# A change to a kernel

A Trainium2 kernel in raw Bass. Each change is traced through the code before it is run; then its result is given, and at the end why.

## The inputs

From the reference program:

~~~python
D_MODEL = 2048
BATCH = 1
SEQ = 256
DEPTH = 1
EPS = 1e-6
NSA_HEAD_DIM = 128
NSA_HEADS = D_MODEL // 256
NSA_KV_GROUPS = 2
NSA_HPG = NSA_HEADS // NSA_KV_GROUPS
NSA_WIDTH = NSA_HEADS * NSA_HEAD_DIM
NSA_KV_WIDTH = NSA_KV_GROUPS * NSA_HEAD_DIM
CMP_BLOCK = 32
CMP_STRIDE = 16
SLC_BLOCK = 64
SLC_TOPK = 16
WINDOW = 512
Q_BLOCK = 128
SEL_BIG = 1e6
RWKV_HEAD_DIM = 64
RWKV_HEADS = D_MODEL // 128
RWKV_WIDTH = RWKV_HEADS * RWKV_HEAD_DIM
W_RANK = 64
A_RANK = 64
G_RANK = 160
LNX_EPS = 64e-5
NSA_COLS = NSA_WIDTH + 6 * NSA_KV_WIDTH + 3 * NSA_HEADS
RWKV_COLS = 3 * RWKV_WIDTH + W_RANK + A_RANK + G_RANK
IN_COLS = NSA_COLS + RWKV_COLS
MIX_WIDTH = NSA_WIDTH + RWKV_WIDTH
MEM_TOKENS = 256
MEM_HEADS = 4
MEM_HEAD_DIM = D_MODEL // MEM_HEADS
N_GROUPS = 4
EXPERTS_PER_GROUP = 8
N_EXPERTS = N_GROUPS * EXPERTS_PER_GROUP
TOP_K_INNER = 2
EXPERT_FF = 256
kernel_name = "hymba_nsa_rwkv7_hiermoe_layer"
~~~

The reference program's inputs, by name, type and shape:

~~~text
x: float32 [1, 256, 2048]
mem: float32 [1, 256, 2048]
ln1_g: float32 [1, 2048]
w_in: float32 [1, 2048, 5944]
cmp_pos_k: float32 [1, 32, 128]
cmp_w1_k: float32 [1, 4096, 128]
cmp_w2_k: float32 [1, 128, 128]
cmp_pos_v: float32 [1, 32, 128]
cmp_w1_v: float32 [1, 4096, 128]
cmp_w2_v: float32 [1, 128, 128]
nsa_norm_g: float32 [1, 1024]
rwkv_mu: float32 [1, 3360]
rwkv_w0: float32 [1, 1024]
rwkv_w_up: float32 [1, 64, 1024]
rwkv_a0: float32 [1, 1024]
rwkv_a_up: float32 [1, 64, 1024]
rwkv_g_up: float32 [1, 160, 1024]
rwkv_k_k: float32 [1, 1024]
rwkv_k_a: float32 [1, 1024]
rwkv_r_k: float32 [1, 16, 64]
rwkv_lnx_g: float32 [1, 1024]
rwkv_lnx_b: float32 [1, 1024]
w_out: float32 [1, 2048, 2048]
ln_mem_g: float32 [1, 2048]
ln2_g: float32 [1, 2048]
wq_mem: float32 [1, 2048, 2048]
wk_mem: float32 [1, 2048, 2048]
wv_mem: float32 [1, 2048, 2048]
wo_mem: float32 [1, 2048, 2048]
ln3_g: float32 [1, 2048]
router_group_w: float32 [1, 2048, 4]
router_group_b: float32 [1, 4]
router_expert_w: float32 [1, 2048, 32]
router_expert_b: float32 [1, 32]
moe_w_gate: float32 [1, 32, 2048, 256]
moe_w_up: float32 [1, 32, 2048, 256]
moe_w_down: float32 [1, 32, 256, 2048]
lnf_g: float32 [2048]
~~~

## The kernel

This version passes the check below. Parts that the changes do not touch are left out, as marked.

~~~python
from contextlib import ExitStack
import concourse.bass as bass
from concourse import mybir
F32 = mybir.dt.float32
F32R = mybir.dt.float32r
I32 = mybir.dt.int32
ALU = mybir.AluOpType
ACT = mybir.ActivationFunctionType
AX = mybir.AxisListType
P = 128
T, D = 256, 2048
NT = T // P
NC = D // P
# ... lines 14 to 26 left out
RW = 1024
MH, MHD = 4, 512
NGR, EPG, NE, FF = 4, 8, 32, 256
CAP = 64
# ... lines 31 to 33 left out
UC = 256
# ... lines 35 to 39 left out
class Progress:
    def __init__(self, sem, steps):
        self.sem, self.steps, self.n = sem, list(steps), 0
        self.value = {k: i + 1 for i, k in enumerate(self.steps)}
        assert len(self.value) == len(self.steps)
    def at(self, key):
        return self.sem, self.value[key]
    def mark(self, key):
        assert self.steps[self.n] == key, (self.steps[self.n], key)
        self.n += 1
        return self.sem, 1
def decoder_layer(nc, x_in, mem, ln1_g, w_in, cmp_pos_k, cmp_w1_k, cmp_w2_k, cmp_pos_v, cmp_w1_v,
# ... lines 52 to 56 left out
    with ctx:
        def sem(name):
            return ctx.enter_context(nc.semaphore(name))
        ARENA = 52992
        FIXED = 25280
        arenas = [ctx.enter_context(nc.sbuf_tensor("arena_fixed", [P, FIXED], F32)),
                  ctx.enter_context(nc.sbuf_tensor("arena_phases", [P, ARENA - FIXED], F32))]
# ... lines 64 to 70 left out
            def take(self, *dims):
                n = 1
                for d in dims:
                    n *= d
                assert self.at + n <= self.end, (self.at, n, self.end)
                k = int(self.at >= FIXED)
                assert k or self.at + n <= FIXED
                v = arenas[k][:, self.at - k * FIXED:self.at + n - k * FIXED]
                self.at += n
                if len(dims) == 1:
                    return v
                names = "abcde"[:len(dims)]
                kw = {c: d for c, d in zip(names[1:], dims[1:])}
                return v.rearrange(f"p ({' '.join(names)}) -> p {' '.join(names)}", **kw)
        UN = NC * UC
# ... lines 86 to 91 left out
        ident = fixed.take(P)
        bd64 = fixed.take(P)
        prm = fixed.take(2 * P)
        prm2 = fixed.take(25)
# ... lines 96 to 98 left out
        gates = fixed.take(2, 24)
# ... lines 100 to 118 left out
        gds = r1.take(2, T)
# ... lines 120 to 122 left out
        tA, tB, tC, tD, tE, tF, tG, tH, tI = (temps[:, i] for i in range(9))
# ... lines 124 to 135 left out
        X = r1.take(2, 2, 4, CH)
        AM = flat_view(tH, 2, 4, CH)
        Ps = flat_view(tE, 2, 4, CH)
        S = r1.take(2, 2, CH)
# ... lines 140 to 146 left out
        r1.at = piece_at[4] + 2 * PW
# ... lines 148 to 200 left out
        hs = over("entries_by_expert", start, NC, 2 * T, dtype=F32)
        r5 = Region(x_end, ARENA - UN)
        lnp, rb = r5.take(NC), r5.take(36)
        hs_pair = over("pair_entries", -(-r5.at // 8) * 8, NC, P, dtype=F32)
        rw, iota_e, not_before = r5.take(NC, 36), r5.take(2 * T), r5.take(P)
        ones, minus, lgT = r5.take(P), r5.take(P), r5.take(T)
        by_tile, upto, lg = r5.take(2, NE), r5.take(2, NE), r5.take(2, 36)
        rtmp, both_sums = r5.take(2, NE), r5.take(36)
        first_entry, last_entry, entry_sum = r5.take(2), r5.take(2), r5.take(2)
        r5.take(-(-(x_end + NC + 36) // 8) * 8 + NC * P - r5.at)
        r5.at = -(-r5.at // 8) * 8
# ... lines 212 to 223 left out
        G_all = over("entry_onehots", entries_end, NT, 2 * T)
# ... lines 225 to 238 left out
        lspl = [over(f"loop_split{i}", at, 2, HU) for i, at in
                enumerate((2 * UN, 3 * UN, ARENA - 2 * UN, ARENA - UN))]
# ... lines 241 to 243 left out
                          dtype=mybir.dt.bfloat16)
        iota_r = r5.take(CAP)
# ... lines 246 to 252 stand in the diff
        wtie = r5.take(EPG)
        osum = r5.take(2)
        ioti = small_i[:, 0:P]
        base_i = small_i[:, P // 2:P // 2 + NE]
        count_i = ctx.enter_context(nc.sbuf_tensor("visit_counts", [P, 4], I32))
# ... lines 258 to 261 left out
        c_ln1, c_lnm, c_ln2, c_nsa, c_w0, c_a0, c_kk, c_ka, c_rk, c_lg, c_lb = (
# ... lines 263 to 267 left out
        banks = ctx.enter_context(nc.psum_tensor("banks", [P, 8, 512], F32))
        bank = [banks[:, i, :] for i in range(8)]
# ... lines 270 to 307 left out
        keys = [k for k, _, _ in units]
        index = {k: n for n, k in enumerate(keys)}
        LOOPS = (("wout", w_out[0]), ("wq", wq_mem[0]), ("wo", wo_mem[0]))
        NLU = D // UC
        NLT = NLU * len(LOOPS)
# ... lines 313 to 319 stand in the diff
        s_w2 = sem("w2_loaded")
        s_x = sem("x_loaded")
# ... lines 322 to 325 left out
        dve_self, act_self, pool_self = sem("dve_self"), sem("act_self"), sem("pool_self")
# ... lines 327 to 331 left out
                ins.then_inc(self.s, 1)
                self.eng.wait_ge(self.s, self.n)
# ... lines 334 to 341 stand in the diff
            k for g in range(NGRP) for k in
            [("ss", g), ("wa", g), ("sb", g), ("bon", g), ("G", g, 0), ("G", g, 1), ("AK", g)]
            + [k for lv in LV for k in [("P", g, lv), ("X", g, lv, 0), ("X", g, lv, 1)][:None if lv < 5 else 1]
               + [("X", g, 5, 1)] * (lv == 5)
# ... lines 346 to 349 left out
        act_rw = Progress(sem("act_rwkv"), [
# ... lines 351 to 355 left out
        dve_rw = Progress(sem("dve_rwkv"), [
# ... lines 357 to 363 left out
        pool_rw = Progress(sem("pool_rwkv"), [
# ... lines 365 to 371 left out
        act_n = Progress(sem("act_norm"), [k for n in NORMS + ("nf",) for k in ([("n1", q, tt) for tt in range(NT) for q in ("sq", "sqrt")]
                                               if n == "n1" else ([] if n in SUMMED else [(n, "sq")]) + [(n, "sqrt")])])
        dve_n = Progress(sem("dve_norm"), [k for n in NORMS for k in
# ... lines 375 to 381 left out
        act_h1 = Progress(sem("tokens_hi"), range(8))
        act_mh = Progress(sem("mem_hi"), range(8))
        dve_ml = Progress(sem("mem_lo"), range(8))
        pe_n = Progress(sem("pe_norm"), [(n, f) for n in NORMS for f in range(fills[n])])
        HT = [(h, tt) for h in range(NH) for tt in range(NT)]
        NHT = len(HT)
        pe_a = Progress(sem("pe_nsa"), ["h", "sum", "kv"] + [
# ... lines 389 to 391 left out
        dve_a = Progress(sem("dve_nsa"), ["cube", "gelu", "kcmp"] + [
            k for i in range(NHT) for k in (("m", i), ("p", i))])
        act_a = Progress(sem("act_nsa"), ["hcw", "hc", "th"] + [
# ... lines 395 to 397 left out
        pool_a = Progress(sem("pool_nsa"), ["blk"])
# ... lines 399 to 415 left out
        pe_m = Progress(sem("pe_mem"), [k for w, h in MEM_ORDER
                                        for k in ([(w, h, 0), (w, h, 1)] if w == "s" else [(w, h)])])
        dve_m = Progress(sem("dve_mem"), [k for h in range(MH) for k in
                                          [("m", h, 0), ("m", h, 1), ("p", h, 0), ("p", h, 1)]])
        act_m = Progress(sem("act_mem"), [k for w, h in MEM_ORDER
# ... lines 421 to 423 left out
        def turned_bank(h):
            return bank[4 + 3 * (h % 2)]
# ... lines 426 to 432 stand in the diff
        last_down = [[sem(f"last_down{k}_quarter{q}_full") for q in range(4)] for k in range(2)]
        onehot_g = sem("moe_slot_onehot")
        pe_hs, act_hs, dve_hs = sem("moe_gathered"), sem("moe_gathered_odd"), sem("moe_gathered_even")
# ... lines 436 to 448 left out
        def gather_bank(c):
            return 4 + c % 4
# ... lines 451 to 497 left out
        def bc(ap, *shape):
            return ap.broadcast_to([ap.shape[0], *shape])
        def flat(ap):
# ... lines 501 to 503 left out
        def _(sp):
            def load(n):
                key, src, c0 = units[n]
                if n >= 2:
                    sp.wait_ge(piece_lo, 4 * (n - 2) + 4)
                if key == "misc2":
                    sp.dma_start(raw_unit(n)[:, :, 32:56], win[:, :, 2560:2584]).then_inc(s_gates, 16)
                    src, dst = win[:, :, R0 + 3 * RW + 256:R0 + 3 * RW + 288], raw_unit(n)[:, :, 0:32]
                else:
                    src, dst = wcols(src, c0), raw_unit(n)
# ... lines 514 to 521 stand in the diff
                src = (rwkv_r_k[0].rearrange("(a b) d -> a (b d)", b=2) if w is None
                       else w[0].rearrange("(a b) -> a b", b=P))
                sp.dma_start(tA[r:r + n, 0, 0:P], src).then_inc(s_prm, 16)
            mu = rwkv_mu
            for r, n, c0, w in ((0, 24, 0, P), (24, 1, 3072, P), (26, 1, 3200, P),
                                (27, 1, 3328, 32)):
                sp.dma_start(tB[r:r + n, 0, 0:w], mu[0, c0:c0 + n * w].rearrange("(a b) -> a b", b=w))\
# ... lines 529 to 536 stand in the diff
                cs = slice(g * 256, g * 256 + 256)
                sp.dma_start(waup[0:64, :], rwkv_w_up[0, :, cs]).then_inc(s_up, 16)
                sp.dma_start(waup[64:P, :], rwkv_a_up[0, :, cs]).then_inc(s_up, 16)
# ... lines 540 to 543 left out
            for n in range(2, NW):
                load(n)
# ... lines 546 to 571 left out
            for n, (_, w) in enumerate(LOOPS):
# ... lines 573 to 582 left out
                if n == 2:
# ... lines 584 to 586 left out
                    sp.dma_start(lnp, ln3_g[0].rearrange("(p c) -> p c", p=P)).then_inc(s_late, 16)
                    sp.dma_start(rw[:, :, 0:NGR], router_group_w[0].rearrange("(c p) n -> p c n", p=P)).then_inc(s_late, 16)
                    sp.dma_start(rw[:, :, NGR:], router_expert_w[0].rearrange("(c p) n -> p c n", p=P)).then_inc(s_late, 16)
                    sp.dma_start(rb[:, 0:NGR], router_group_b[0].partition_broadcast(P)).then_inc(s_late, 16)
                    sp.dma_start(rb[:, NGR:], router_expert_b[0].partition_broadcast(P)).then_inc(s_late, 16)
# ... lines 592 to 629 left out
            sp.wait_ge(*pe_r.at("flat"))
# ... lines 631 to 642 left out
            sp.wait_ge(*dve_r.at("ovi"))
# ... lines 644 to 659 left out
        def _(pe):
# ... lines 661 to 663 left out
            def product(k):
                n, r = divmod(k, 2 * NC)
                key, p = keys[n], k // 8
# ... lines 667 to 707 left out
            def norm_transpose(name, f, src, by, free, place=part):
# ... lines 709 to 711 left out
                for j in range(4):
                    c = 4 * c4 + j
                    mm = pe.matmul(bank[4 + f % 4][:, j * P:j * P + P], src[:, tt, c * P:c * P + P], by[:, tt, :],
                                   start=True, stop=True)
                mm.then_inc(*pe_n.mark((name, f)))
            def token_transpose(name, f, added, free):
# ... lines 718 to 720 left out
                    pe.wait_ge(*free(f - 4))
                for j in range(4):
# ... lines 723 to 737 stand in the diff
                    pe.wait_ge(*act_proj.at("misc2"))
                    for tt in range(NT):
                        mm = pe.matmul(bank[3][:, 32 * tt:32 * tt + 24], gate_rows[32:56, tt * P:tt * P + P],
                                       ident[32:56, 32:56], start=True, stop=True)
                    mm.then_inc(*pe_c.mark("gates"))
            heads2 = bd64.rearrange("p (h c) -> p h c", h=2)[:, :, 0]
            def head_sums(b, src):
# ... lines 745 to 755 left out
            for g in range(NGRP):
                pe.wait_ge(*dve_rw.at(("kx2", g)))
                head_sums(4, tG).then_inc(*pe_rw.mark(("ss", g)))
                pe.wait_ge(s_up, 64 * (g + 1))
                if g == 0:
                    pe.wait_ge(*act_c.at("tm"))
                    pe.wait_ge(*dve_c.at("gates"))
# ... lines 763 to 806 left out
                for lv in LV:
# ... lines 808 to 810 left out
                    else:
                        pe.wait_ge(*pool_rw.at(("AM", g, lv)))
                        pe.wait_ge(*dve_rw.at(("X", g, lv - 1, 0)))
# ... lines 814 to 820 left out
                    if lv > 1:
                        pe.wait_ge(*dve_rw.at(("X", g, lv - 1, 1)))
                    else:
                        pe.wait_ge(*dve_rw.at(("AK", g)))
                    if lv < 5:
# ... lines 826 to 829 left out
                        mm.then_inc(*pe_rw.mark(("X", g, lv, 0)))
# ... lines 831 to 834 left out
                    mm.then_inc(*pe_rw.mark(("X", g, lv, 1)))
# ... lines 836 to 856 left out
                for c in range(NCH):
# ... lines 858 to 861 left out
                    else:
                        pe.wait_ge(*dve_rw.at(("X", g, 5, 1)))
# ... lines 864 to 911 left out
                if g == 0:
                    pe.wait_ge(*dve_c.at("gds"))
# ... lines 914 to 976 left out
            def nsa_transposes(i):
# ... lines 978 to 986 left out
                pe.transpose(bank[6][0:NCMP, 0:P], p_[:, 2 * T:2 * T + NCMP], ident).then_inc(*pe_a.mark(("t", i)))
# ... lines 988 to 1112 left out
            logits(12).then_inc(*pe_r.mark("flat"))
            def keep_busy(n):
                for i in range(n):
                    pe.matmul(bank[7][:, 0:T], h3[:, i % NC, 0, 0, :], flat(h3[:, i % NC, 0]), start=True, stop=True)
            pe.wait_ge(*act_r.at(("h3hi", PAIRS - 1)))
            keep_busy(4)
            pe.wait_ge(*act_r.at("flat"))
            pe.wait_ge(*dve_r.at("flat"))
            for tt in range(NT):
                mm = pe.matmul(bank[3][:, tt * 64:tt * 64 + 36], lgT[0:100, tt * P:tt * P + P], both_sums[0:100, :],
# ... lines 1123 to 1150 stand in the diff
                for tt in range(NT):
                    mm = pe.matmul(bank[b][:, c0:c0 + 3], G[:, tt, g0:g0 + P], weights(tt),
                                   start=tt == 0, stop=tt == 1)
                return mm
            def pair_slots(p):
                if p == 0:
                    pe.wait_ge(*dve_r.at("weights"))
# ... lines 1158 to 1232 left out
            def scatter(p, q):
                for f in (2 * q, 2 * q + 1):
                    if f % 2 == 0:
                        pe.wait_ge(dve_os, 4 * p + q + 1)
                    if f >= 4 and q % 2 == 0:
                        pe.wait_ge(dve_sc, 8 * p + f - 3)
# ... lines 1239 to 1246 stand in the diff
                if p:
                    pair_slots(p)
# ... lines 1249 to 1252 left out
                else:
                    for c in range(8, NC):
                        gather(c)
# ... lines 1256 to 1310 left out
        def _(act):
# ... lines 1312 to 1323 left out
            def copy_out(n):
                key = keys[n]
# ... lines 1326 to 1332 left out
                elif key[0] == "rkv":
                    act.wait_ge(*(dve_rw.at(("mix", key[1] - 1)) if key[1] else dve_c.at("mixm")))
                    ins = nc.scalar.copy(zraw[:, 2 * key[2]:2 * key[2] + 2, 1:T + 1], b2(i))
                else:
                    j = key[1]
                    if key[0] in ("vs", "vw"):
                        dst = vsw[:, ("vs", "vw").index(key[0])]
                    elif key[0] == "mv":
                        dst = vm[:, :, j * UC:j * UC + UC]
                    else:
                        into, at = {"q": (qT, 2 * j), "kc": (kvc, 0), "vc": (kvc, 2), "mk": (kmT, 2 * j),
                                    "ks": (ksw, 0), "kw": (ksw, 2)}[key[0]]
                        dst = into[:, at:at + 2, :]
                    ins = nc.scalar.copy(dst, b2(i))
                ins.then_inc(*act_proj.mark(key))
            def ready(func, k):
                A(warmed[:, 2 * k:2 * k + 2], warm, func)
            act.wait_ge(*pool_c.at("warm"))
            ready(ACT.Sqrt, 0)
            for tt in range(NT):
                act.wait_ge(x_tile[tt], 16)
                A(first_square_junk[:, tt, :], x_slot[:, tt, :], ACT.Square, accum_out=rms_s[:, tt:tt + 1])\
# ... lines 1355 to 1361 stand in the diff
                for j in range(4):
                    c = 4 * c4 + j
                    ins = A(dst(c)[:, tt * P:tt * P + P], bank[4 + f % 4][:, j * P:j * P + P], ACT.Copy, scale=col(gain + c))
# ... lines 1365 to 1386 left out
            for f in range(8):
                normed_hi("n1", f, c_ln1, chunk_hi, by_half).then_inc(*act_h1.mark(f))
# ... lines 1389 to 1392 left out
            act.wait_ge(*pool_c.at("masks"))
            gap()
            gap()
            act.wait_ge(*dve_c.at("mixm"))
            A(wad[0:64, :], wad[0:64, :], ACT.Tanh)
            A(gds[:, 0, :], z[:, 1, :], ACT.Tanh, scale=0.5)
            A(gds[0:32, 1, :], z[0:32, 3, :], ACT.Tanh, scale=0.5).then_inc(*act_c.mark("tm"))
            for n in range(2, FIRST):
                gap()
            for g in range(NGRP):
# ... lines 1403 to 1445 left out
                nc.scalar.copy(flat(tA), bank[7][:, :]).then_inc(*act_rw.mark(("ys", g)))
# ... lines 1447 to 1479 left out
            nc.scalar.copy(flat(hc), bank[2][:, P:P + 64]).then_inc(*act_a.mark("hc"))
# ... lines 1481 to 1590 left out
            for what, h in MEM_ORDER:
# ... lines 1592 to 1598 left out
                elif what == "t":
# ... lines 1600 to 1602 left out
                    nc.scalar.copy(flat(mpT[:, h % 2]), turned_bank(h)[:, :]).then_inc(*act_m.mark(("t", h)))
# ... lines 1604 to 1618 left out
            act.wait_ge(*pe_r.at("flat"))
            act.wait_ge(*pool_c.at("sums"))
            nc.scalar.copy(lgT[0:36, :], bank[2][0:36, 0:T]).then_inc(*act_r.mark("flat"))
            act.wait_ge(*dve_r.at("gd"))
# ... lines 1623 to 1632 stand in the diff
                    ins = nc.scalar.copy(hs_pair[:, o, e * CAP:e * CAP + CAP], hs[:, o, bass.ds(first[e], CAP)])
                ins.then_inc(act_pair, 1)
            def tanh(b):
# ... lines 1636 to 1642 left out
                hidden(p % 2).then_inc(act_tT, 1)
            def down(p, q):
                act.wait_ge(pe_dq, 4 * p + q + 1)
# ... lines 1646 to 1651 stand in the diff
                gathered(q, first)
            act.wait_ge(*dve_r.at("ovi"))
            nov = act.value_load(count_i[0:1, 0:1], min_val=0, max_val=1)
# ... lines 1655 to 1704 left out
        def _(dve):
# ... lines 1706 to 1725 left out
            def normed_out(name, f, gcol):
                tt, c4 = part(f)
                dve.wait_ge(*pe_n.at((name, f)))
                g_ = prm[:, gcol + 4 * c4:gcol + 4 * c4 + 4].unsqueeze(2)
                V.tensor_tensor(hT[:, 4 * c4:4 * c4 + 4, tt * P:tt * P + P], b2(4 + f % 4, 4), bc(g_, 4, P), ALU.mult)\
                    .then_inc(*dve_n.mark((name, "out", f)))
            def normed_lo(f, gain, dst, hi, place=part):
                tt, c4 = place(f)
                o = slice(tt * P, tt * P + P)
                for j in range(4):
                    c = 4 * c4 + j
                    ins = V.scalar_tensor_tensor(out=dst(c)[:, o], in0=bank[4 + f % 4][:, j * P:j * P + P], scalar=col(gain + c),
# ... lines 1738 to 1743 stand in the diff
                V.tensor_scalar(r_, s_, 1.0 / D, EPS, ALU.mult, ALU.add).then_inc(*dve_n.mark(("n1", "var", tt)))
# ... lines 1745 to 1756 stand in the diff
                    .then_inc(piece_lo, 1)
            filling, passed, issued = Filling(GAPS, 0, 32 * NW), [0], [NPW]
# ... lines 1759 to 1766 left out
            for f in range(8):
                dve.wait_ge(*act_h1.at(f))
                normed_lo(f, c_ln1, lambda c: hid_lo[:, c, :], chunk_hi, by_half).then_inc(*dve_n.mark(("n1", "out", f)))
                if f == 3:
# ... lines 1771 to 1776 stand in the diff
                for j in range(n):
                    ins = V.scalar_tensor_tensor(out=dst[j], in0=tmp[0:rows, j, :], scalar=prm[0:rows, mucol + j:mucol + j + 1],
                                                 in1=zraw[0:rows, i + j, 1:T + 1], op0=ALU.mult, op1=ALU.add)
# ... lines 1780 to 1785 left out
            shift_mix([z[0:32, 3, :]], 3, 1, 32, c_mu + 27, tC).then_inc(*dve_c.mark("mixm"))
            dve.wait_ge(*act_c.at("tm"))
            V.tensor_scalar(gds[0:32, 1, :], gds[0:32, 1, :], 0.5, 0.5, ALU.mult, ALU.add)
            V.tensor_scalar(gds[:, 0, :], gds[:, 0, :], 0.5, 0.5, ALU.mult, ALU.add).then_inc(*dve_c.mark("gds"))
            for n in range(3, FIRST):
                gap()
            dve.wait_ge(*pe_c.at("gates"))
            V.tensor_scalar(gates, b2(3, 16)[:, 0:2, 0:24], 0.5, 0.5, ALU.mult, ALU.add).then_inc(*dve_c.mark("gates"))
            dve.wait_ge(*pool_c.at("masks"))
            for g in range(NGRP):
# ... lines 1796 to 1805 left out
                V.tensor_tensor(tG, tF, tF, ALU.mult).then_inc(*dve_rw.mark(("kx2", g)))
# ... lines 1807 to 1813 left out
                V.tensor_copy(by_head(tI), bc(small_k.unsqueeze(2), 8, CH)).then_inc(*dve_rw.mark(("kn", g)))
# ... lines 1815 to 1824 left out
                V.tensor_tensor(tA, tD, tA, ALU.subtract).then_inc(*dve_rw.mark(("D", g)))
# ... lines 1826 to 1866 left out
                for lv in LV:
                    gap()
                    for i in range(2):
                        if lv == 5 and i == 0:
                            continue
                        dve.wait_ge(*pe_rw.at(("X", g, lv, i)))
                        if lv > 1:
                            dve.wait_ge(*dve_rw.at(("X", g, lv - 1, i)))
# ... lines 1875 to 1882 left out
                        ins.then_inc(*dve_rw.mark(("X", g, lv, i)))
# ... lines 1884 to 1902 left out
                V.tensor_tensor(tC, tB, tB, ALU.mult).then_inc(*dve_rw.mark(("yc", g)))
# ... lines 1904 to 1910 left out
                V.tensor_copy(by_head(tC), bc(small_v.unsqueeze(2), 8, CH)).then_inc(*dve_rw.mark(("vn", g)))
# ... lines 1912 to 1945 left out
            V.tensor_copy(flat(vcmp)[0:NCMP], bank[3][0:NCMP, P:3 * P]).then_inc(*dve_a.mark("kcmp"))
# ... lines 1947 to 1951 left out
            dve.wait_ge(*pool_c.at("nsa"))
            for i in range(NHT + 2):
# ... lines 1954 to 1982 left out
                if 0 < i <= NHT:
                    gap2()
                    if i == NHT:
                        dve.wait_ge(src_hi, 1)
                        V.tensor_tensor(over_concat[:, NC // 2:, :], concatT[:, NC // 2:, :], rwkv_hi[:, :, :].bitcast(F32),
                                        ALU.subtract).then_inc(src_lo, 1)
# ... lines 1989 to 2078 left out
            for f in range(8):
# ... lines 2080 to 2082 left out
                if f == 3:
# ... lines 2084 to 2086 left out
                    tokens_lo(PAIRS - 1).then_inc(*dve_r.mark("h3lo"))
            dve.wait_ge(*pe_r.at("flat"))
            dve.wait_ge(*pool_c.at("sums"))
            V.tensor_copy(lgT[64:100, :], bank[2][64:100, 0:T]).then_inc(*dve_r.mark("flat"))
# ... lines 2091 to 2146 stand in the diff
                link(TT(late_entry, entry, bc(edge.unsqueeze(1), 2, NE), ALU.is_gt))
                link(TT(posm, entry, bc(base.unsqueeze(1), 2, NE), ALU.subtract))
                return TT(posm, posm, late_entry, ALU.mult)
            dve.wait_ge(*pe_r.at("cnt"))
            link(V.tensor_copy(edge, bank[0][:, 0:NE]))
# ... lines 2152 to 2161 stand in the diff
                link(V.reciprocal(pg, pg))
                link(TT(pg, pg, factor2, ALU.mult))
                dve.wait_ge(*act_r.at("e2"))
                link(V.tensor_scalar(w1_, e2, 1.0, None, ALU.add))
                link(V.reciprocal(w1_, w1_))
                link(TT(w1_, w1_, pg, ALU.mult))
                link(TT(w2_, w1_, e2, ALU.mult))
                link(V.tensor_scalar(w1_, w1_, 0.5, None, ALU.mult))
                link(V.tensor_scalar(w2_, w2_, 0.5, None, ALU.mult))
                link(TT(c8, o1, bc(w1_.unsqueeze(2), 2, EPG), ALU.mult))
                link(TT(eq8, o2, bc(w2_.unsqueeze(2), 2, EPG), ALU.mult))
                link(TT(c8, c8, eq8, ALU.add))
                V.tensor_copy(comb[:, :, :, 0], bc(rms_r.unsqueeze(2), 2, NPAIR))
                for t in range(NT):
                    for e in range(2):
                        ins = TT(comb[:, t, :, 1 + e].rearrange("p (g j) -> p g j", g=NGR), bc(goh[:, t].unsqueeze(2), NGR, EPG // 2),
                                 bc(c8[:, t].rearrange("p (j e) -> p e j", e=2)[:, e].unsqueeze(1), NGR, EPG // 2), ALU.mult)
                ins.then_inc(*dve_r.mark("weights"))
            def pair_copied(o, first):
                for e in range(2):
# ... lines 2182 to 2191 stand in the diff
                V.tensor_copy(Gt[:, into, :, :], bank[turned][:, at:at + 2 * P].rearrange("p (a b) -> p a b", a=2))
                V.tensor_scalar(half_factor[:, into:into + 1], bank[b][:, c0:c0 + 1], 0.5, None, ALU.mult)
                for e in range(2):
                    o = slice(e * CAP, e * CAP + CAP)
# ... lines 2196 to 2216 left out
            def added(b, f):
                xs = x[:, f % 2, f // 2 * 512:f // 2 * 512 + 512]
                return TT(xs, xs, bank[b][:, :], ALU.add)
            def add(p, f):
                dve.wait_ge(pe_sc, 8 * p + f + 1)
                added(scatter_bank(f) if p < NPAIR - 2 else last_bank(f), f).then_inc(dve_sc, 1)
            dve.wait_ge(*dve_r.at("base"))
# ... lines 2224 to 2229 stand in the diff
                pair_slots(p)
                if 0 < p < NPAIR - 1:
# ... lines 2232 to 2252 left out
            with dve.If(nov > 0):
                dve.wait_ge(squared, SUMMED["nf"] - 4)
                V.tensor_copy(osum[:, 0:1], osum[:, 1:2]).then_inc(over_done, 1)
                with dve.Fori(0, ROUNDS - 1) as r:
                    V.tensor_scalar(edge, edge, float(CAP), None, ALU.add).then_inc(over_base, 1)
# ... lines 2258 to 2261 left out
                    TT(late_entry, entry, bc(edge.unsqueeze(1), 2, NE), ALU.is_gt).then_inc(over_base, 1)
                    dve.wait_ge(over_base, r * 5 + 3)
                    TT(posm, entry, bc(base.unsqueeze(1), 2, NE), ALU.subtract).then_inc(over_base, 1)
                    dve.wait_ge(over_base, r * 5 + 4)
                    TT(posm, posm, late_entry, ALU.mult).then_inc(over_base, 1)
                    with dve.Fori(0, NPAIR) as j:
# ... lines 2268 to 2271 left out
                        V.tensor_copy(round_pos, posm[:, :, bass.ds(j * 2, 2)]).then_inc(over_g, 1)
# ... lines 2273 to 2293 left out
                        V.tensor_copy(osum[:, 0:1], osum[:, 1:2]).then_inc(over_done, 1)
# ... lines 2295 to 2303 left out
        def _(pool):
# ... lines 2305 to 2309 left out
            G_.memset(warm, 0.0).then_inc(*pool_c.mark("warm"))
            G_.memset(tA[:, 0, 0:P], 0.0)
            G_.memset(tB[:, 0, 0:P], 0.0).then_inc(*pool_c.mark("clear"))
            link(G_.memset(ident, 0.0))
            link(select(ident, ALU.not_equal, 0, [[-1, P]], 1, fill=1.0))
            G_.memset(zraw, 0.0).then_inc(*pool_c.mark("ident"))
# ... lines 2316 to 2349 left out
            G_.tensor_copy(maskc[:, 0, 15:16], maskc[:, 0, 15:16]).then_inc(*pool_c.mark("masks"))
# ... lines 2351 to 2383 left out
            G_.tensor_copy(biasw[:, 0, 0:1], biasw[:, 0, 0:1]).then_inc(*pool_c.mark("nsa"))
# ... lines 2385 to 2388 left out
            select(both_sums, ALU.not_equal, -64, [[-1, 36]], 1, fill=1.0).then_inc(*pool_c.mark("sums"))
# ... lines 2390 to 2403 left out
            ins.then_inc(*pool_c.mark("moe"))
            def copied_pair(p):
                first = [pool.value_load(base_i[0:1, 2 * p + e:2 * p + e + 1], min_val=0, max_val=2 * T - CAP)
# ... lines 2407 to 2413 left out
            pool.wait_ge(*dve_r.at("posm"))
            for k in range(NQUAD):
# ... lines 2416 to 2422 left out
                if k == 0:
                    pool.wait_ge(act_hs, NC // 2)
                    pool.wait_ge(dve_hs, NC // 2)
# ... lines 2426 to 2445 left out
    for i, (shape, dtype) in enumerate(_OUTS):
# ... lines 2447 to 2452 left out
~~~

## The check

Each version is built for the chip and then run in the instruction-level simulator with its race detector on. The run must end, and the outputs must be finite and agree with the reference within bounds. A version can fail by a data race, a semaphore race, a deadlock, NaN or inf, wrong values, a read of memory that it has not written, or a refusal by the build. The simulator fills memory that was never written with NaN and refuses most reads of bytes that still belong to an earlier tile. The race detector takes semaphore waits and drains, with what follows from them, as order. Queue order serves between TensorE's matmuls and transposes, except in the row-tile case below; on another engine it does not order a compute instruction's write after an earlier compute instruction's read, whatever the distance. It also counts as data races, when nothing orders them, two engines on one PSUM bank and 32-partition quadrant, reads included; two matmuls from different row tiles of one tiling mode into one bank and quadrant; and two Pool instructions in which different Q7 cores both read or both write the same 16 partitions, the cores being counted from each operand's start partition. A wait on an engine's compute instruction covers its earlier compute instructions. Most reads of SBUF or PSUM bytes last written under another tensor's name are refused, padding included.

## Change 1, to the kernel above

~~~diff
--- before.py
+++ after.py
@@ -246,7 +246,7 @@
         entry, late_entry = r5.take(2, NE), r5.take(2, NE)
         edge, base = r5.take(NE), r5.take(NE)
         gd_, ge, geq, goh = (r5.take(2, NGR) for _ in range(4))
-        rmax, rtop, pg, m2, e2, w1_, w2_ = (r5.take(2) for _ in range(7))
+        rmax, rtop, pg, m1, m2, e2, w1_, w2_ = (r5.take(2) for _ in range(8))
         d8, eq8, o1, o2, c8 = (r5.take(2, EPG) for _ in range(5))
         comb = r5.take(2, NPAIR, 3)
         routed, posm = r5.take(2, NE), r5.take(2, NE)
@@ -313,7 +313,7 @@
         assert NLU % 2 == 0
         raw_full = [sem(f"raw_weights_full{s}") for s in range(2)]
         piece_hi, piece_lo, piece_read = sem("piece_hi"), sem("piece_lo"), sem("piece_read")
-        s_prm = sem("params_loaded")
+        s_prm, s_ln1 = sem("params_loaded"), sem("first_gain_loaded")
         s_up = sem("up_loaded")
         s_gates = sem("gate_weights_loaded")
         s_mem = [sem(f"mem_tile{tt}_loaded") for tt in range(NT)]
@@ -334,8 +334,8 @@
         TOKMAJOR = ("vs", "vw", "mv")
         act_proj = Progress(sem("act_projection_copied"), keys)
         pool_c = Progress(sem("pool_constants"), ["warm", "clear", "ident", "masks", "nsa", "sums", "moe"])
-        pe_c = Progress(sem("pe_params"), ["prm", "gates"])
-        dve_c = Progress(sem("dve_params"), ["prm", "mixm", "gds", "gates"])
+        pe_c = Progress(sem("pe_params"), ["ln1", "prm", "gates"])
+        dve_c = Progress(sem("dve_params"), ["ln1", "prm", "mixm", "gds", "gates"])
         act_c = Progress(sem("act_params"), ["tm"])
         LV = range(1, 6)
         pe_rw = Progress(sem("pe_rwkv"), [
@@ -426,7 +426,7 @@
         def output_banks(h):
             return (2, 3) if h % 2 else (5, 6)
         pe_r = Progress(sem("pe_router"), ["flat", "logits", "pos", "cnt"])
-        dve_r = Progress(sem("dve_router"), ["h3lo", "flat", "gd", "goh", "m2", "routed", "all", "base", "posm", "ovi", "weights"])
+        dve_r = Progress(sem("dve_router"), ["h3lo", "flat", "goh", "chosen", "routed", "gd", "m2", "all0", "all", "base", "posm", "ovi", "weights"])
         act_r = Progress(sem("act_router"), [("h3hi", i) for i in range(NLU // 2)] + ["flat", "ge", "e2"])
         unit_full = [sem(f"expert_unit{i}_full") for i in range(NSLOT)]
         pe_gu, pe_dq = sem("moe_gate_up_half"), sem("moe_down_quarter")
@@ -514,8 +514,10 @@
                 sp.dma_start(dst, src).then_inc(raw_full[n % 2], 16)
             for tt in range(NT):
                 sp.dma_start(x_slot[:, tt, :], x_in[0, tt * P:tt * P + P, :]).then_inc(x_tile[tt], 16)
+            sp.dma_start(tG[0:NC, 0, 0:P], ln1_g[0].rearrange("(a b) -> a b", b=P)).then_inc(s_ln1, 16)
+            load(0)
             sp.wait_ge(*pool_c.at("clear"))
-            rows = ((ln1_g, 0, 16), (ln_mem_g, 16, 16), (ln2_g, 32, 16), (nsa_norm_g, 48, 8),
+            rows = ((ln_mem_g, 16, 16), (ln2_g, 32, 16), (nsa_norm_g, 48, 8),
                     (rwkv_w0, 56, 8), (rwkv_a0, 64, 8), (rwkv_k_k, 72, 8), (rwkv_k_a, 80, 8),
                     (None, 88, 8), (rwkv_lnx_g, 96, 8), (rwkv_lnx_b, 104, 8), (ln3_g, 112, 16))
             for w, r, n in rows:
@@ -529,8 +531,7 @@
                   .then_inc(s_prm, 16)
             sp.dma_start(tB[28:60, 0, 0:P], cmp_pos_k[0]).then_inc(s_prm, 16)
             sp.dma_start(tB[60:92, 0, 0:P], cmp_pos_v[0]).then_inc(s_prm, 16)
-            for n in range(2):
-                load(n)
+            load(1)
             def load_up(g):
                 if g:
                     sp.wait_ge(*pe_rw.at(("g", g - 1)))
@@ -723,15 +724,17 @@
                     c = 4 * c4 + j
                     mm = pe.transpose(bank[4 + f % 4][:, j * P:j * P + P], x[:, tt, c * P:c * P + P], ident)
                 mm.then_inc(*pe_n.mark((name, f)))
+            pe.wait_ge(*pool_c.at("ident"))
+            pe.wait_ge(s_ln1, 16)
+            pe.matmul(bank[2][:, 2 * P:2 * P + NC], tG[0:NC, 0, 0:P], ident[0:NC, 0:NC], start=True, stop=True)\
+              .then_inc(*pe_c.mark("ln1"))
             for f in range(8):
                 if f in (0, 2):
                     pe.wait_ge(*dve_n.at(("n1", "diag", f // 2)))
                 norm_transpose("n1", f, x_slot, dg, lambda i: dve_n.at(("n1", "out", i)), by_half)
-                if f == 1:
-                    pe.wait_ge(s_prm, 16 * 18)
-                    pe.wait_ge(*pool_c.at("ident"))
-                    pe.transpose(bank[2][:, 0:P], tA[:, 0, 0:P], ident)
-                    pe.transpose(bank[2][:, P:2 * P], tB[:, 0, 0:P], ident).then_inc(*pe_c.mark("prm"))
+            pe.wait_ge(s_prm, 16 * 17)
+            pe.transpose(bank[2][:, 0:P], tA[:, 0, 0:P], ident)
+            pe.transpose(bank[2][:, P:2 * P], tB[:, 0, 0:P], ident).then_inc(*pe_c.mark("prm"))
             for n in range(FIRST):
                 gap()
                 if n == FIRST - 2:
@@ -1123,28 +1126,28 @@
                                start=True, stop=True)
             mm.then_inc(*pe_r.mark("logits"))
             keep_busy(32)
+            pe.wait_ge(*dve_r.at("chosen"))
+            both_tiles = bank[3][:, 0:2 * 64].rearrange("p (a b) -> p a b", a=2)[:, :, 0:NE]
+            pe.matmul(both_tiles, not_before, routed, start=True, stop=False)
+            pe.matmul(bank[3][:, 0:NE], minus, routed[:, 1, :], start=False, stop=False)
             pe.wait_ge(*dve_r.at("routed"))
-            for tt in range(NT):
-                at = bank[3][:, 64 * tt:64 * tt + NE]
-                for t in range(NT):
-                    pe.matmul(at, ones, upto[:, t, :], start=t == 0, stop=False)
-                if tt == 0:
-                    pe.matmul(at, minus, routed[:, 1, :], start=False, stop=False)
-                mm = pe.matmul(at, not_before, routed[:, tt, :], start=False, stop=True)
+            for t in range(NT):
+                mm = pe.matmul(both_tiles, ones, bc(upto[:, t, :].unsqueeze(1), 2, NE), start=False, stop=t == 1)
             mm.then_inc(*pe_r.mark("pos"))
             for src, at in ((routed, 0), (upto, 64)):
                 for tt in range(NT):
                     mm = pe.matmul(bank[0][:, at:at + NE], ones, src[:, tt, :], start=tt == 0, stop=tt == 1)
             mm.then_inc(*pe_r.mark("cnt"))
-            keep_busy(14)
-            def gather(c):
+            keep_busy(8)
+            def gather(c, tiles=range(NT)):
                 if c >= 4:
                     pe.wait_ge(act_hs if c % 2 else dve_hs, (c - 4) // 2 + 1)
-                for tt in range(NT):
+                for tt in tiles:
                     for part in range(2):
                         mm = pe.matmul(bank[gather_bank(c)][:, :], h3[:, c, part, tt, :], G_all[:, tt, :],
                                        start=tt + part == 0, stop=tt + part == 2)
-                mm.then_inc(pe_hs, 1)
+                if tt:
+                    mm.then_inc(pe_hs, 1)
             def slots(g0, weights, turned, at, b, c0):
                 for tt in range(NT):
                     pe.transpose(bank[turned][:, at + tt * P:at + tt * P + P], G[:, tt, g0:g0 + P], ident)
@@ -1239,8 +1242,13 @@
                     elif f < 2:
                         pe.wait_ge(dve_gt, min(p + 2, NPAIR))
                     scattered(scatter_bank(f), f, q, p % 2).then_inc(pe_sc, 1)
+            pe.wait_ge(*dve_r.at("all0"))
+            for c in range(4):
+                gather(c, (0,))
             pe.wait_ge(*dve_r.at("all"))
-            for c in range(8):
+            for c in range(4):
+                gather(c, (1,))
+            for c in range(4, 8):
                 gather(c)
             for p in range(NPAIR - 1):
                 gate_up(p, 0)
@@ -1355,7 +1363,7 @@
                     .then_inc(*act_n.mark(("n1", "sq", tt)))
                 act.wait_ge(*dve_n.at(("n1", "var", tt)))
                 A(rms_s[:, tt:tt + 1], rms_r[:, tt:tt + 1], ACT.Sqrt).then_inc(*act_n.mark(("n1", "sqrt", tt)))
-            act.wait_ge(*dve_c.at("prm"))
+            act.wait_ge(*dve_c.at("ln1"))
             def normed_hi(name, f, gain, dst, place=part):
                 tt, c4 = place(f)
                 act.wait_ge(*pe_n.at((name, f)))
@@ -1623,10 +1631,13 @@
             A(ge, gd_, ACT.Exp).then_inc(*act_r.mark("ge"))
             act.wait_ge(*dve_r.at("m2"))
             A(e2, m2, ACT.Exp).then_inc(*act_r.mark("e2"))
-            def gathered(q, first):
+            def scaled(q):
                 for c in (4 * q + 1, 4 * q + 3):
                     act.wait_ge(pe_hs, c + 1)
                     A(hs[:, c, :], bank[gather_bank(c)][:, :], ACT.Copy, scale=lnp[:, c:c + 1]).then_inc(act_hs, 1)
+            def gathered(q, first):
+                if q:
+                    scaled(q)
                 act.wait_ge(act_hs, 2 * q + 2)
                 o = slice(4 * q + 1, 4 * q + 4, 2)
                 for e in range(2):
@@ -1646,6 +1657,7 @@
                 if p or q >= 2:
                     act.wait_ge(pe_sc, 8 * p + 2 * q - 2)
                 down_hi(q).then_inc(act_os, 1)
+            scaled(0)
             act.wait_ge(*dve_r.at("base"))
             first = [act.value_load(base_i[0:1, e:e + 1], min_val=0, max_val=2 * T - CAP) for e in range(2)]
             for q in range(4):
@@ -1738,6 +1750,8 @@
                                                  in1=hi(c)[:, o].bitcast(F32), op0=ALU.mult, op1=ALU.subtract)
                 return ins
             dve.wait_ge(*pool_c.at("ident"))
+            dve.wait_ge(*pe_c.at("ln1"))
+            V.tensor_copy(prm[:, c_ln1:c_ln1 + NC], bank[2][:, 2 * P:2 * P + NC]).then_inc(*dve_c.mark("ln1"))
             for tt in range(NT):
                 r_, s_ = rms_r[:, tt:tt + 1], rms_s[:, tt:tt + 1]
                 dve.wait_ge(*act_n.at(("n1", "sq", tt)))
@@ -1745,12 +1759,6 @@
                 dve.wait_ge(*act_n.at(("n1", "sqrt", tt)))
                 link(V.reciprocal(r_, s_))
                 V.tensor_scalar(dg[:, tt, :], ident, r_, None, ALU.mult).then_inc(*dve_n.mark(("n1", "diag", tt)))
-            dve.wait_ge(*pe_c.at("prm"))
-            link(V.tensor_copy(prm, bank[2][:, 0:2 * P]))
-            V.tensor_scalar(prm2[:, 0:16], prm[:, c_w0:c_w0 + 16], 0.5, None, ALU.mult)
-            link(V.tensor_scalar(prm2[:, 16:24], prm[:, c_ka:c_ka + 8], -1.0, 1.0, ALU.mult, ALU.add))
-            V.tensor_copy(prm2[:, 24:25], prm2[:, 23:24])\
-                .then_inc(*dve_c.mark("prm"))
             def piece_rest(p):
                 dve.wait_ge(piece_hi, p + 1)
                 V.tensor_tensor(piece_half(p, 1), raw_piece(p), piece_half(p, 0).bitcast(F32), ALU.subtract)\
@@ -1771,6 +1779,12 @@
                     piece_rest(0)
             for p in range(1, NPW):
                 piece_rest(p)
+            dve.wait_ge(*pe_c.at("prm"))
+            link(V.tensor_copy(prm[:, NC:], bank[2][:, NC:2 * P]))
+            V.tensor_scalar(prm2[:, 0:16], prm[:, c_w0:c_w0 + 16], 0.5, None, ALU.mult)
+            link(V.tensor_scalar(prm2[:, 16:24], prm[:, c_ka:c_ka + 8], -1.0, 1.0, ALU.mult, ALU.add))
+            V.tensor_copy(prm2[:, 24:25], prm2[:, 23:24])\
+                .then_inc(*dve_c.mark("prm"))
             def shift_mix(dst, i, n, rows, mucol, tmp):
                 link(V.tensor_tensor(tmp[0:rows, 0:n], zraw[0:rows, i:i + n, 0:T], zraw[0:rows, i:i + n, 1:T + 1],
                                      ALU.subtract))
@@ -2091,56 +2105,50 @@
             dve.wait_ge(*pool_c.at("moe"))
             dve.wait_ge(*pe_r.at("logits"))
             TT = V.tensor_tensor
-            def first_only(dst, eq, w):
-                n = w.shape[-1]
-                link(TT(dst, eq, bc(w.unsqueeze(1), 2, n), ALU.mult))
+            def first_only(dst, src, top, w):
+                for t in range(NT):
+                    ins = V.scalar_tensor_tensor(out=dst[:, t], in0=src[:, t], scalar=top[:, t:t + 1], in1=w,
+                                                 op0=ALU.is_equal, op1=ALU.mult)
+                link(ins)
                 link(V.tensor_reduce(rtop, dst, AX.X, ALU.max))
-                link(TT(dst, dst, bc(rtop.unsqueeze(2), 2, n), ALU.is_equal))
+                return TT(dst, dst, bc(rtop.unsqueeze(2), 2, w.shape[-1]), ALU.is_equal)
             for tt in range(NT):
                 ins = V.scalar_tensor_tensor(out=lg[:, tt, :], in0=bank[3][:, tt * 64:tt * 64 + 36],
                                              scalar=rms_r[:, tt:tt + 1], in1=rb, op0=ALU.mult, op1=ALU.add)
             link(ins)
             link(V.tensor_reduce(rmax, lg[:, :, 0:NGR], AX.X, ALU.max))
-            TT(gd_, lg[:, :, 0:NGR], bc(rmax.unsqueeze(2), 2, NGR), ALU.subtract).then_inc(*dve_r.mark("gd"))
-            dve.wait_ge(*dve_r.at("gd"))
-            link(V.tensor_scalar(geq, gd_, 0.0, None, ALU.is_equal))
-            link(TT(goh, geq, bc(wtie[:, 0:NGR].unsqueeze(1), 2, NGR), ALU.mult))
-            link(V.tensor_reduce(rtop, goh, AX.X, ALU.max))
-            TT(goh, goh, bc(rtop.unsqueeze(2), 2, NGR), ALU.is_equal).then_inc(*dve_r.mark("goh"))
+            first_only(goh, lg[:, :, 0:NGR], rmax, wtie[:, 0:NGR]).then_inc(*dve_r.mark("goh"))
             dve.wait_ge(*dve_r.at("goh"))
             lge = lg[:, :, NGR:].rearrange("p t (g j) -> p t j g", g=NGR)
             tmp = rtmp.rearrange("p t (j g) -> p t j g", g=NGR)
             link(TT(tmp, lge, bc(goh.unsqueeze(2), 2, EPG, NGR), ALU.mult))
             link(V.tensor_reduce(d8, tmp, AX.X, ALU.add))
-            link(V.tensor_reduce(rmax, d8, AX.X, ALU.max))
-            link(TT(d8, d8, bc(rmax.unsqueeze(2), 2, EPG), ALU.subtract))
-            link(V.tensor_scalar(eq8, d8, 0.0, None, ALU.is_equal))
-            first_only(o1, eq8, wtie)
+            link(V.tensor_reduce(m1, d8, AX.X, ALU.max))
+            link(first_only(o1, d8, m1, wtie))
             link(V.scalar_tensor_tensor(out=flat(d8), in0=flat(o1), scalar=BIG, in1=flat(d8), op0=ALU.mult, op1=ALU.add))
-            V.tensor_reduce(m2, d8, AX.X, ALU.max).then_inc(*dve_r.mark("m2"))
-            dve.wait_ge(*dve_r.at("m2"))
-            link(TT(eq8, d8, bc(m2.unsqueeze(2), 2, EPG), ALU.is_equal))
-            first_only(o2, eq8, wtie)
+            link(V.tensor_reduce(m2, d8, AX.X, ALU.max))
+            link(first_only(o2, d8, m2, wtie))
             link(TT(eq8, o1, o2, ALU.add))
             for t in range(NT):
                 ins = TT(routed[:, t].rearrange("p (g j) -> p g j", g=NGR), bc(goh[:, t].unsqueeze(2), NGR, EPG),
                          bc(eq8[:, t].unsqueeze(1), NGR, EPG), ALU.mult)
-            link(ins)
+            ins.then_inc(*dve_r.mark("chosen"))
+            dve.wait_ge(*dve_r.at("chosen"))
             V.tensor_tensor_scan(flat(upto), flat(by_tile), flat(routed), 0.0, ALU.mult, ALU.add)\
                 .then_inc(*dve_r.mark("routed"))
+            TT(gd_, lg[:, :, 0:NGR], bc(rmax.unsqueeze(2), 2, NGR), ALU.subtract).then_inc(*dve_r.mark("gd"))
+            TT(m2, m2, m1, ALU.subtract).then_inc(*dve_r.mark("m2"))
             dve.wait_ge(*pe_r.at("pos"))
             link(V.scalar_tensor_tensor(out=entry, in0=bank[3][:, 0:2 * 64].rearrange("p (a b) -> p a b", a=2)[:, :, 0:NE],
                                         scalar=1.0, in1=routed, op0=ALU.add, op1=ALU.mult))
             V.tensor_reduce(last_entry, entry, AX.X, ALU.max)
             link(V.tensor_reduce(entry_sum, entry, AX.X, ALU.add))
             link(TT(first_entry, entry_sum, last_entry, ALU.subtract))
-            for tt in range(NT):
-                ins = V.tensor_scalar(G_all[:, tt, :], iota_e, last_entry[:, tt:tt + 1], None, ALU.is_equal)
-            link(ins)
-            for tt in range(NT):
-                ins = V.scalar_tensor_tensor(out=G_all[:, tt, :], in0=iota_e, scalar=first_entry[:, tt:tt + 1],
-                                             in1=G_all[:, tt, :].bitcast(F32), op0=ALU.is_equal, op1=ALU.add)
-            ins.then_inc(*dve_r.mark("all"))
+            for tt, key in enumerate(("all0", "all")):
+                link(V.tensor_scalar(G_all[:, tt, :], iota_e, last_entry[:, tt:tt + 1], None, ALU.is_equal))
+                V.scalar_tensor_tensor(out=G_all[:, tt, :], in0=iota_e, scalar=first_entry[:, tt:tt + 1],
+                                       in1=G_all[:, tt, :].bitcast(F32), op0=ALU.is_equal, op1=ALU.add)\
+                    .then_inc(*dve_r.mark(key))
             def bases():
                 return V.tensor_scalar(base, edge, float(2 * T - CAP), None, ALU.min)
             def slot_numbers():
@@ -2152,10 +2160,17 @@
             link(TT(edge, bank[0][:, 64:64 + NE], edge, ALU.subtract))
             link(bases())
             V.tensor_copy(base_i, base).then_inc(*dve_r.mark("base"))
+            def scaled(c):
+                dve.wait_ge(pe_hs, c + 1)
+                V.tensor_scalar(hs[:, c, :], bank[gather_bank(c)][:, :], lnp[:, c:c + 1], None, ALU.mult)\
+                    .then_inc(dve_hs, 1)
+            def overflow():
+                link(V.tensor_scalar(osum[:, 1:2], osum[:, 0:1], float(CAP), None, ALU.is_gt))
+                V.tensor_copy(count_i[:, 0:1], osum[:, 1:2]).then_inc(*dve_r.mark("ovi"))
+            scaled(0)
             slot_numbers().then_inc(*dve_r.mark("posm"))
             link(V.tensor_reduce(osum[:, 0:1], bank[0][:, 0:NE], AX.X, ALU.max))
-            link(V.tensor_scalar(osum[:, 1:2], osum[:, 0:1], float(CAP), None, ALU.is_gt))
-            V.tensor_copy(count_i[:, 0:1], osum[:, 1:2]).then_inc(*dve_r.mark("ovi"))
+            scaled(2)
             def expert_weights():
                 dve.wait_ge(*act_r.at("ge"))
                 link(V.tensor_reduce(pg, ge, AX.X, ALU.add))
@@ -2182,10 +2197,9 @@
                     ins = V.tensor_copy(hs_pair[:, o, e * CAP:e * CAP + CAP], hs[:, o, bass.ds(first[e], CAP)])
                 return ins
             def gathered(q, first):
-                for c in (4 * q, 4 * q + 2):
-                    dve.wait_ge(pe_hs, c + 1)
-                    V.tensor_scalar(hs[:, c, :], bank[gather_bank(c)][:, :], lnp[:, c:c + 1], None, ALU.mult)\
-                        .then_inc(dve_hs, 1)
+                if q:
+                    scaled(4 * q)
+                    scaled(4 * q + 2)
                 dve.wait_ge(dve_hs, 2 * q + 2)
                 pair_copied(slice(4 * q, 4 * q + 3, 2), first).then_inc(dve_pair, 1)
             def slots(turned, at, b, c0, into):
@@ -2224,6 +2238,8 @@
             first = [dve.value_load(base_i[0:1, e:e + 1], min_val=0, max_val=2 * T - CAP) for e in range(2)]
             for q in range(4):
                 gathered(q, first)
+                if q == 0:
+                    overflow()
                 if q == 1:
                     expert_weights()
             for p in range(NPAIR):
~~~

### Trace

1. Hunks in order.
 - `m1` joins the `r5.take(2)` row: 2 more floats per partition.
 - New semaphore `s_ln1`. `pe_c` and `dve_c` gain "ln1"; `dve_r` is reordered and gains "chosen" and "all0".
 - SP: `ln1_g` goes to `tG[0:16, 0, 0:P]`, `load(0)` precedes the "clear" wait, and `rows` loses an entry.
 - PE: a small matmul into bank 2 columns 256:272; the parameter transposes move after the eight norm fills, with the wait at 16*17.
 - PE router: position matmuls merged over both tiles in bank 3; `gather` split by tile for c 0..3 (banks 4..7).
 - ACT: waits "ln1" instead of "prm"; `scaled(0)` moves ahead of the "base" wait.
 - DVE: early copy of 16 `prm` columns, the rest later; routing rewritten; "all0"/"all" per tile; `scaled` and `overflow` split out.

2. Parameter count. The old list had 12 rows, 4 `mu` loads and 2 `cmp_pos` loads, 18 in all, matching `16 * 18`. Eleven rows remain, and 11+4+2 = 17 matches `16 * 17`. Rows 0..15 of `tA` now hold the Pool memset's zeros, which were written before "clear", so the full transpose reads written bytes. The wait agrees with the loads.

3. The ln1 matmul. `pe.matmul(bank[2][:, 2 * P:2 * P + NC], tG[0:NC, 0, 0:P], ident[0:NC, 0:NC], ...)` has K=16, M=128, N=16, all based at partition 0. The Trainium skill's TensorE page gives `lhsT.T @ rhs`, so column a holds gain a*128+p, the layout of transposed `tA` rows 0..15. PE waits `s_ln1` at 16 and Pool "ident", so both operands are written. The later DVE write of `tG` at "kx2" follows DVE's wait on `pe_c` "ln1". Whether an unseen early buffer shares `tG` is not printed.

4. Can the prm transposes hit bank 2 while DVE reads the ln1 columns? Fill 0 waits `dve_n.at(("n1", "diag", 0))`, marked later in DVE's program than the ln1 copy; a wait on an engine's compute instruction covers its earlier compute instructions. The transposes come after fill 7, so they are ordered.

5. Users of `prm`. ACT's first `normed_hi` calls use `c_ln1` only, and columns 0..15 are written before `dve_c` "ln1". `prm[:, NC:]` later writes columns 16..255, disjoint from what ACT reads. ACT passes `dve_c.at("mixm")` before the tanh and RWKV work, and "mixm" follows "prm" on DVE. DVE's `normed_lo` reads its own ln1 copy after `act_h1.at(f)`, and ACT got there through `dve_c` "ln1", so that read-after-write has a semaphore chain. The later copy is linked before `prm2` is computed.

6. Does the later DVE read of bank 2 meet PE products? Before, fill 4's wait on ("n1","out",0) put DVE's read ahead of all products. Now PE goes from the transposes straight to `gap()`, and DVE reads once `pe_c` "prm" arrives, with no return wait. This is safe only if early products stay out of bank 2. The lines choosing the product bank are left out. The gates matmul uses bank 3 amid the products, and DVE reads it while products continue; this suggests the products use lower banks, but does not prove it. This remains the main unseen risk.

7. Startup cycle? SP issues every parameter DMA before any `piece_lo` wait, since `load(0)` and `load(1)` have n < 2. PE needs DVE outs 0..3 for fills 4..7; DVE's outs need ACT's `act_h1`; ACT needs `dve_c` "ln1" and, for each fill, PE's `pe_n`. DVE's prm wait comes after `piece_rest`, and PE reaches the transposes with no piece dependence. No cycle among the printed lines. `pe_c` marks run ln1, prm, gates; `dve_c` marks run ln1, prm, mixm, gds, gates.

8. Routing arithmetic. `first_only` compares each tile with its `[P, 1]` top, multiplies by `w`, reduces to `rtop` and compares again; links separate producers and consumers. `rmax` is no longer overwritten by the expert maximum, so late `gd_` is still the group logits minus the group maximum. `m2 - m1` equals the old shifted `m2`. Unshifted `d8` chooses the same maxima. `m2` is overwritten only after o2's pointer read, which links cover. DVE marks goh, chosen, routed, gd, m2, all0, all, base, posm, ovi, weights, the declared order, with ovi at q=0 and weights at q=1.

9. Positions. `both_tiles` is `[P, 2, 32]` at step 64, `routed` is `[P, 2, 32]`, and the broadcast `upto[t]` has the same shape. The first matmul with `start=True` clears the bank's bits and overwrites both tiles; the others add. Tile 0 gets not_before·routed0 + minus·routed1 + ones·(upto0+upto1); tile 1 lacks only the minus term, as before. The PSUM page's rule that a matmul without `first_mm` adds where the bit is set supports this. DVE's read of the logits in bank 3 is linked before "chosen". The scan and PE both only read `routed`.

10. Split gather. For c=0..3 the tile 0 call runs start True/False and stop False/False, with no increment since `tt` is 0. The tile 1 call continues with start False, stops at part 1 and increments. The four open groups occupy banks 4,5,6,7, one each; the last `keep_busy` on bank 7 is earlier on PE. After c=3, `pe_hs` is 4. c=4 needs `dve_hs` 1, c=5 `act_hs` 1, c=6 `dve_hs` 2, c=7 `act_hs` 2. `G_all` tile 0 is complete at "all0" while DVE writes only tile 1.

11. Early scaling. ACT waits `pe_hs` at 2 and 4 and reads banks 5 and 7. DVE takes banks 4 and 6 at counts 1 and 3. Neither wait needs "base", so no cycle forms. Could `hs` writes destroy a live buffer? They follow "all" through `pe_hs`, and DVE's counterparts already coexist with `posm`. The full layout at `start` is left out.

12. `hs_pair` covers 2048 floats over `rw` through `entry_sum`, whose takes total 2034. Its writes still follow "base". That covers DVE's use of `lg`, `upto`, `iota_e`, and, through the `cnt` wait, PE's use of `ones`. `osum` lies past the padding, so `overflow()` after q=0 reads intact bytes.

13. Bank 0: `osum` is now reduced after `scaled(0)`. Could `gate_up` overwrite the counts? PE's gather(6) waits `dve_hs` 2, from `scaled(2)`, issued after the linked `osum` reduction. `gate_up` follows gather(7), so the read is finished.

14. Space grows 8 bytes per partition and the total cannot be formed. `gathered` at q=1 waits 4 on each counter, and scaled 4 and 6 (or 5 and 7) supply it.

15. Weighing: no printed line yields a failure. The riskiest new access is DVE's late read of bank 2, resting on unseen product banks. The riskiest visible move, the bank 0 reduction after `scaled(0)`, is closed by gather(6)'s wait on `dve_hs`. The forecast is a pass; if it fails, a data race in bank 2 or an aliased early buffer is likeliest.

Verdict before the run: it passes the check (chance of passing: 80 in 100).

### Result

The version passed the check. It also gave the right result on a Trainium2 chip.

## Why change 1 passed

A near version failed with a data race:

~~~text
PsumBankConflict: PSUM bank conflict (core 0): PE WRITE(banks) and the earlier DVE READ(banks) both use PSUM bank 0, partitions 0-31, and nothing orders them: the earlier instruction is DVE instruction #957 and engine PE is only synchronized with DVE instructions through #956.
Prior Instruction I-13722 : DVE TensorReduce out=[dt.float32@arena_phases_set+23216:[[27712, 128], [1, 1]]] in=[dt.float32@banks_set:[[4096, 128], [1, 32]]] op=AluOpType.max axis=AxisListType.X  update:S[dve_self]++1
[cut]
~~~

From that version to this one:

~~~diff
--- before.py
+++ after.py
@@ -2166,9 +2166,9 @@
                     .then_inc(dve_hs, 1)
             def overflow():
-                link(V.tensor_reduce(osum[:, 0:1], bank[0][:, 0:NE], AX.X, ALU.max))
                 link(V.tensor_scalar(osum[:, 1:2], osum[:, 0:1], float(CAP), None, ALU.is_gt))
                 V.tensor_copy(count_i[:, 0:1], osum[:, 1:2]).then_inc(*dve_r.mark("ovi"))
             scaled(0)
             slot_numbers().then_inc(*dve_r.mark("posm"))
+            link(V.tensor_reduce(osum[:, 0:1], bank[0][:, 0:NE], AX.X, ALU.max))
             scaled(2)
             def expert_weights():
~~~

The likeliest break was the maximum that DVE reads from `bank[0][:, 0:NE]` for `osum`. This change delays it past `scaled(0)`, while PE goes on to later work that writes bank 0; the message shows such a PE write, likely in `gate_up`, whose body is left out.

What keeps it right is position. `link(V.tensor_reduce(osum[:, 0:1], bank[0][:, 0:NE], AX.X, ALU.max))` stands before `scaled(2)`, and `link` makes DVE wait for its completion. `scaled(2)` makes the second `dve_hs` increment. `gather(6)` waits for (6-4)//2+1 = 2 of it, before any `gate_up`, so the read has ended.

The near version had the reduction inside `overflow()`, called after `gathered(0, first)`. The message names the pair: PE WRITE on bank 0 against DVE TensorReduce #957, with PE synchronized only through #956. #956 is likely the last copy of `pair_copied`, which raises `dve_pair`. The reduction sat after the increments that PE waited for, and no later one covered it.

The rule, that a PE write and a DVE read of one bank and quadrant need an order, comes from the check, the message and the Trainium skill's PSUM page, which calls the collision a hardware error. The near version on a chip: not run.

The trace in hindsight. Step 13 decided it: it named the bank 0 reduction, and `gather(6)` waiting for `dve_hs` 2 recounts correctly. The totals 17 loads and 2034 floats recount as well.

Step 6 rested on the left-out product banks, step 3 on an unseen sharer of `tG`, and step 11 on the unseen layout at `start`. The pass shows that the checker found no conflict in any of them. Step 15 ranked bank 2 above bank 0 as the risk; the near version shows that the printed bank 0 order was a real break point.

To carry over. When a PSUM read is moved later on an engine, find the exact increment that the bank's next writer waits for, and check that the read completes before it, not merely near it.
